# A change to a kernel

A Trainium2 kernel in raw Bass. Each change is traced through the code before it is run; then its result is given, and at the end why.

## The inputs

From the reference program:

~~~python
D_MODEL = 1024
BATCH = 1
SEQ = 256
DEPTH = 2
CHUNK = 64
CONV_W = 512
CONV_K = 31
SGU_W = 512
SGU_GROUPS = 4
SGU_CHUNK = 128
ATTN_HEADS = 8
ATTN_HEAD_DIM = 64
ATTN_W = ATTN_HEADS * ATTN_HEAD_DIM
ATTN_LEFT_CHUNKS = 8
ATTN_BAND = (ATTN_LEFT_CHUNKS + 1) * CHUNK
REL_MIN = -(CHUNK - 1)
REL_MAX = 128
N_REL = REL_MAX - REL_MIN + 1
N_BRANCH = 3
N_IN = 2 * CONV_W + 2 * SGU_W + 3 * ATTN_W + N_BRANCH * D_MODEL
D_FF = 2816
N_EXPERTS = 8
TOP_K = 2
D_FF_EXPERT = 3584
N_DENSE = (DEPTH + 1) // 2
N_MOE = DEPTH // 2
EPS = 1e-6
NEG_INF = -1e30
kernel_name = "hybrid_conv_sgu_chunkattn_moe_trunk"
_drawn_inputs = setup_inputs
def setup_inputs(seed: int = 0) -> dict:
    key = jax.random.key(seed)
    ks = iter(jax.random.split(key, 32))
    def nrm(shape, scale):
        return jax.random.normal(next(ks), shape, jnp.float32) * scale
    L, D = DEPTH, D_MODEL
    return {
        "x": nrm((BATCH, SEQ, D), 1.0),
        "mix_norm_g": 1.0 + nrm((L, D), 0.02),
        "w_in": nrm((L, D, N_IN), D ** -0.5),
        "b_gate": nrm((L, N_BRANCH * D), 0.02),
        "conv_dw_w": nrm((L, CONV_K, CONV_W), CONV_K ** -0.5),
        "conv_dw_b": nrm((L, CONV_W), 0.02),
        "conv_ln_g": 1.0 + nrm((L, CONV_W), 0.02),
        "conv_ln_b": nrm((L, CONV_W), 0.02),
        "conv_out_w": nrm((L, CONV_W, D), CONV_W ** -0.5),
        "sgu_ln_g": 1.0 + nrm((L, SGU_W), 0.02),
        "sgu_ln_b": nrm((L, SGU_W), 0.02),
        "sgu_ws": nrm((L, SGU_GROUPS, SGU_CHUNK, SGU_CHUNK), SGU_CHUNK ** -0.5),
        "sgu_bs": 1.0 + nrm((L, SGU_GROUPS, SGU_CHUNK), 0.02),
        "sgu_out_w": nrm((L, SGU_W, D), SGU_W ** -0.5),
        "attn_rel_bias": nrm((L, ATTN_HEADS, N_REL), 0.1),
        "attn_out_w": nrm((L, ATTN_W, D), ATTN_W ** -0.5),
        "w_out": nrm((L, D, D), D ** -0.5),
        "ffn_norm_g": 1.0 + nrm((L, D), 0.02),
        "ffn_w_gate": nrm((N_DENSE, D, D_FF), D ** -0.5),
        "ffn_w_up": nrm((N_DENSE, D, D_FF), D ** -0.5),
        "ffn_w_down": nrm((N_DENSE, D_FF, D), D_FF ** -0.5),
        "moe_router": nrm((N_MOE, D, N_EXPERTS), D ** -0.5),
        "moe_w_gate": nrm((N_MOE, N_EXPERTS, D, D_FF_EXPERT), D ** -0.5),
        "moe_w_up": nrm((N_MOE, N_EXPERTS, D, D_FF_EXPERT), D ** -0.5),
        "moe_w_down": nrm((N_MOE, N_EXPERTS, D_FF_EXPERT, D), D_FF_EXPERT ** -0.5),
        "final_norm_g": 1.0 + nrm((D,), 0.02),
    }
def setup_inputs(seed=0):
    import zlib
    import numpy as np
    out = dict(_drawn_inputs(seed))
    spreads = {}
    factors = {'b_gate': 4.015, 'attn_rel_bias': 3.887, 'final_norm_g': 2.814}
    for name, (base, spread) in spreads.items():
        noise = np.random.default_rng([zlib.crc32(name.encode()), seed]).standard_normal(out[name].shape)
        drawn = base * np.exp(spread * noise) if base else spread * noise
        out[name] = __import__('jax').numpy.asarray(drawn.astype(out[name].dtype))
    for name, factor in factors.items():
        out[name] = (out[name] * factor).astype(out[name].dtype)
    return out
~~~

## The kernel

This version passes the check below. Parts that the changes do not touch are left out, as marked.

~~~python
from contextlib import ExitStack
import concourse.bass as bass
from concourse import mybir
F32 = mybir.dt.float32
F32R = mybir.dt.float32r
I32 = mybir.dt.int32
U32 = mybir.dt.uint32
ACT = mybir.ActivationFunctionType
ALU = mybir.AluOpType
AX = mybir.AxisListType
P = 128
D, T, L = 1024, 256, 2
KD, NT = D // P, T // P
CW, TAPS, CG = 512, 31, 4
HEADS, HD = 8, 64
CHUNK, N_REL = 64, 192
FT = 2816 // P
NE, FE = 8, 3584
NJ = FE // 512
# ... lines 20 to 22 left out
UNIT = 1024
RAW, SPLIT, AHEAD = 12, 6, 5
MIX_UNITS, FFN_UNITS, MOE_UNITS = 72, 3 * FT, 12 * NJ
MIX_A, FFN_A = 44, 2 * FT
MIX_BASE = [0, MIX_UNITS + FFN_UNITS]
FFN_BASE = MIX_UNITS
MOE_BASE = MIX_BASE[1] + MIX_UNITS
# ... lines 30 to 32 left out
Y_USES = 9
BRANCH_UNIT = [28, 40, 52]
BRANCH_GATE = [8, 0, 16]
SLOT_OF_HEAD = [28 + 2 * h for h in range(HEADS)]
C_MIXG, C_GATEB, C_CONVW, C_CONVB, C_LNG, C_LNB, C_FFNG = 0, 8, 32, 156, 160, 164, 168
C_LAYER = 176
def at(constant, turn, stride):
    return constant if turn is None else turn * stride + constant
class Order:
    def __init__(self, eng, sem):
        self.eng, self.sem, self.n, self.turn, self.stride = eng, sem, 0, None, 0
    def value(self, back=0):
        return at(self.n - back, self.turn, self.stride)
    def mark(self, ins):
        ins.then_inc(self.sem, 1)
        self.n += 1
    def link(self, ins):
        self.mark(ins)
        self.eng.wait_ge(self.sem, self.value())
# ... lines 52 to 57 left out
def trunk(nc, x, w_in, conv_out_w, sgu_out_w, attn_out_w, w_out, ffn_w_gate, ffn_w_up, ffn_w_down,
          moe_router, moe_w_gate, moe_w_up, moe_w_down, params, sgu_ln_g, sgu_ln_b, sgu_wsT, sgu_bs,
          rel_reversed, ffn_norm_g, final_norm_g, out):
    with ExitStack() as ctx:
        def sb(name, shape, dt=F32):
            return ctx.enter_context(nc.sbuf_tensor(name, shape, dt))
        def sem(name):
            return ctx.enter_context(nc.semaphore(name))
        raw = sb("raw", [P, RAW, UNIT])
# ... lines 67 to 77 left out
        conv_hi, conv_lo = quarter(br_ab, 2, 4), quarter(br_ab, 3, 4)
        attn_hi, attn_lo = quarter(br_c, 0, 4), quarter(br_c, 1, 4)
# ... lines 80 to 97 left out
        cacc = sb("cacc", [P, CG, T])
# ... lines 99 to 103 left out
        csq = um
        qT = sb("qT", [P, 4, T])
        kT = sb("kT", [P, 4, T])
        v_att = sb("v_att", [P, NT, ATTN_W := HEADS * HD])
# ... lines 108 to 110 left out
        S = probs[:, 0:768].rearrange("p (b n) -> p b n", b=2)
        pT = probs[:, 768:1536].rearrange("p (b n) -> p b n", b=2)
# ... lines 113 to 127 left out
        small = sb("small", [P, 64])
# ... lines 129 to 139 left out
        iota_i = v_att[:, 1, 128:256].bitcast(I32)
# ... lines 141 to 143 left out
        weight = sb("weight", [P, NT, NE + 1])
        sel = sb("sel", [P, 2, NE])
        scratch = nc.dram_tensor("rel_rows", (L, HEADS, 384), F32).ap()
        bank = [ctx.enter_context(nc.psum_tensor(f"bank{n}", [P, 512], F32)) for n in range(8)]
        raw_loaded = [sem(f"raw_loaded{n}") for n in range(RAW)]
# ... lines 149 to 155 stand in the diff
            sem("rel_in"), sem("rel_out"), sem("bias_in"), sem("bias_ready"))
        bias_turned, bias_read = sem("bias_turned"), sem("bias_read")
        sumsq, xn_ready, xt_made, xt_hi, xt_lo = (
            sem("sumsq"), sem("xn_ready"), sem("xt_made"), sem("xt_hi"), sem("xt_lo"))
        first_tile_made, h_ready = sem("first_tile_made"), sem("h_ready")
        conv_v, conv_p = sem("conv_v"), sem("conv_p")
        tap_made, tap_added = sem("tap_made"), sem("tap_added")
        mean_made, centred, squared, var_made, conv_norm, conv_act, conv_y, conv_hi_s, conv_lo_s = (
            sem("mean_made"), sem("centred"), sem("squared"), sem("var_made"), sem("conv_norm"),
            sem("conv_act"), sem("conv_y"), sem("conv_hi"), sem("conv_lo"))
        vn_ready, mix_made, um_ready, um_hi, um_lo = (
            sem("vn_ready"), sem("mix_made"), sem("um_ready"), sem("um_hi"), sem("um_lo"))
        s_made, s_read, s_max, s_exp, p_ready, pt_made, pt_read, o_made, o_hi, o_lo = (
            sem("s_made"), sem("s_read"), sem("s_max"), sem("s_exp"), sem("p_ready"),
            sem("pt_made"), sem("pt_read"), sem("o_made"), sem("o_hi"), sem("o_lo"))
        mrg_ready, mrg_hi_s, mrg_lo_s = sem("mrg_ready"), sem("mrg_hi"), sem("mrg_lo")
        fh_hi_s, fh_lo_s = sem("fh_hi"), sem("fh_lo")
        wide_loaded, xg_ready, tok_hi_s, tok_lo_s, route_read = (
            sem("wide_loaded"), sem("xg_ready"), sem("tok_hi"), sem("tok_lo"), sem("route_read"))
        router_in, route_const, logits_made, gap_ready, gap_exp, chosen_ready, rank_made, flag_ready = (
            sem("router_in"), sem("route_const"), sem("logits_made"), sem("gap_ready"), sem("gap_exp"),
            sem("chosen_ready"), sem("rank_made"), sem("flag_ready"))
        pick_ready, gathered, slots_a, slots_v = (
            sem("pick_ready"), sem("gathered"), sem("slots_a"), sem("slots_v"))
        pickT_made, pickT_read = sem("pickT_made"), sem("pickT_read")
# ... lines 181 to 193 stand in the diff
                if u >= RAW:
                    sp.wait_ge(lo_made, at(u - RAW + 1, turn, 12))
                dst = raw[:, u % RAW, :]
# ... lines 197 to 203 stand in the diff
                u = base
                def columns(c):
                    nonlocal u
# ... lines 207 to 237 left out
            def load_ffn(f, turn=None, down=True):
                u = FFN_BASE + (2 + 3 * (f - 1) if f else 0)
                c = at(f * P, turn, 4 * P)
                load(u, KD, wg[:, :, bass.ds(c, P)], turn)
                load(u + 1, KD, wu[:, :, bass.ds(c, P)], turn)
# ... lines 243 to 260 stand in the diff
                        one(1, dn[:, 4 * j + k:4 * j + k + 1, :])
                for j in range(NJ):
                    for w in (g, up):
                        for k in range(0, KD, 2):
                            one(2, w[:, k:k + 2, j * 512:(j + 1) * 512])
                    if j:
                        down(j - 1)
                down(NJ - 1)
            load_mix(0)
            load_ffn(0, down=False)
            with sp.Fori(0, 5) as turn:
                for f in range(1, 5):
                    load_ffn(f, turn)
            load_ffn(FT - 1)
            load(FFN_BASE + FFN_UNITS - 1, 1, wd[FT - 1])
# ... lines 276 to 289 stand in the diff
                sp.dma_start(o[i], xn_tok[:, i, :]).then_inc(out_stored, 16)
            sp.wait_ge(out_stored, 16 * NT)
        @block.scalar
        def _(act):
            order = Order(act, act_step)
            def split_hi(u, turn=None, stride=12):
                act.wait_ge(raw_loaded[u % RAW], at(16 * (u // RAW + 1), turn, 16 * stride // RAW))
                if u >= SPLIT or turn is not None:
                    act.wait_ge(unit_used, at(u - SPLIT + 1, turn, stride))
                act.activation(whi[:, u % SPLIT, :], raw[:, u % RAW, :], ACT.Copy).then_inc(hi_made, 1)
# ... lines 300 to 306 stand in the diff
                                   accum_out=small[:, i:i + 1]).then_inc(sumsq, 1)
            def norm_hi(n, gain):
                for k in range(KD):
                    act.wait_ge(xt_made, 4 * n + k // 2 + 1)
                    act.activation(xT_hi[:, k, :], bank[4 + k // 2][:, (k % 2) * T:(k % 2 + 1) * T],
                                   ACT.Copy, scale=gain[:, k:k + 1]).then_inc(xt_hi, 1)
            def mix(layer):
                base, heads, y0 = MIX_BASE[layer], HEADS * layer, Y_USES * layer
# ... lines 315 to 317 left out
                def tap(k):
                    if k == 0:
                        act.wait_ge(a_read[1], uses0 + 4)
                    if k >= 3:
                        act.wait_ge(tap_added, (TAPS - 1) * layer + k - 2)
                    for c in (2, 3):
                        dst = tap_prod[:, k % 2, c - 2, :] if k else cacc[:, c, :]
                        act.activation(dst, cin[:, c, k:k + T], ACT.Copy,
                                       scale=pcol(layer, C_CONVW + TAPS * c + k)).then_inc(tap_made, 1)
                taps_done = 0
                for u in range(MIX_UNITS):
# ... lines 329 to 339 left out
                    elif 8 <= u < 12:
                        used(u)
                        act.activation(uT[:, u - 8, :], bank[u % 2][:, 0:T], ACT.Gelu).then_inc(a_read[u % 2], 1)
# ... lines 343 to 346 left out
                    elif 16 <= u < 24:
                        used(u)
                        dst = (qT if u < 20 else kT)[:, u % 4, :]
                        act.activation(dst, bank[u % 2][:, 0:T], ACT.Copy).then_inc(a_read[u % 2], 1)
                    elif u == 27:
                        used(u)
                        for i in range(NT):
                            act.activation(v_att[:, i, :], bank[2 + i][:, :], ACT.Copy).then_inc(y_read[i], 1)
                    if 20 <= u < 24:
                        act.wait_ge(bias_turned, 4 * layer + u - 19)
                        act.activation(bias_t[:, 2 * (u - 20):2 * (u - 20) + 2, :],
                                       bank[4 + u % 2][:, :].rearrange("p (a t) -> p a t", a=2),
                                       ACT.Copy).then_inc(bias_read, 1)
                    if u == 19:
                        act.wait_ge(um_ready, layer + 1)
                        act.activation(sgu_hi, um, ACT.Copy).then_inc(um_hi, 1)
                    for b in range(3):
                        g = u - BRANCH_UNIT[b]
                        if 0 <= g < 12 and g % 3 < 2:
                            m, yi = 2 * (g // 3) + g % 3, 4 * b + g // 3
                            parity = m % 2
                            if yi >= 2:
                                act.wait_ge(y_read[yi % 2], y0 + 3 + yi // 2)
                            used(u)
# ... lines 371 to 393 stand in the diff
                            act.wait_ge(s_max, heads + hd + 1)
                            for q, (a, b) in enumerate(((0, 256), (256, 384))):
                                act.activation(S[:, hd % 2, a:b], S[:, hd % 2, a:b], ACT.Exp,
                                               bias=small[:, 8 + 2 * (hd % 2) + q:9 + 2 * (hd % 2) + q],
                                               accum_out=small[:, 12 + 2 * (hd % 2) + q:13 + 2 * (hd % 2) + q])\
                                   .then_inc(s_exp, 1)
                        if u == s + 3:
                            act.wait_ge(pt_made, heads + hd + 1)
                            if hd >= 2:
                                act.wait_ge(o_made, heads + hd - 1)
# ... lines 404 to 410 stand in the diff
                        act.activation(mrg_hi[:, 2 * pair:2 * pair + 2, :], merged[:, 2 * pair:2 * pair + 2, :],
                                       ACT.Copy, scale=0.5).then_inc(mrg_hi_s, 1)
            def ffn_silu(f, turn=None):
                u = FFN_BASE + (2 + 3 * (f - 1) if f else 0)
                act.wait_ge(unit_used, at(u + 1, turn, 12))
                if f >= 2 or turn is not None:
                    act.wait_ge(a_read[1], at(FFN_A_BASE // 2 + f - 1, turn, 4))
                act.activation(f_sl[:, f % 2, :], bank[0][:, 0:T], ACT.Silu).then_inc(a_read[0], 1)
            def ffn_hi(f, turn=None):
# ... lines 420 to 422 left out
                act.activation(fh_hi[:, f % 2, :], f_h[:, f % 2, :], ACT.Copy).then_inc(fh_hi_s, 1)
# ... lines 424 to 430 left out
            def expert(rnd, e):
                u0 = MOE_BASE + MOE_UNITS * NE * rnd
                for k in range(MOE_UNITS):
# ... lines 434 to 437 left out
                    if j < NJ and q == 3:
                        c = NJ * (NE * rnd) + j
                        act.wait_ge(unit_used, at(u0 + k + 1, e, MOE_UNITS))
                        act.wait_ge(a_read[1], at(MOE_A_USES + c, e, NJ))
                        act.activation(e_sl, bank[0][:, :], ACT.Silu).then_inc(a_read[0], 1)
                    if j == 1 and q == 8:
                        act.wait_ge(pickT_made, at(NE * rnd + 1, e, 1))
                        act.activation(pickT, bank[7][:, 0:T], ACT.Copy).then_inc(pickT_read, 1)
# ... lines 446 to 455 left out
            def gather_read(n, e=None, rounds=(0, 2)):
                for r in rounds:
                    act.wait_ge(gathered, at(4 * n + r + 1, e, 4))
                    act.activation(slot_parts[r // 2][:, 0:4, :], bank[3][:, :], ACT.Copy).then_inc(slots_a, 1)
# ... lines 460 to 462 left out
            act.wait_ge(par_loaded, 16)
# ... lines 464 to 481 left out
            for i in range(NT):
                act.wait_ge(xg_ready, i + 1)
                act.activation(tok_hi[:, i, :], xn_tok[:, i, :], ACT.Copy).then_inc(tok_hi_s, 1)
            for k in range(4):
                act.wait_ge(xt_made, 4 * 3 + k + 1)
                act.activation(routeT[:, 2 * k:2 * k + 2, :], bank[4 + k][:, :].rearrange("p (a t) -> p a t", a=2),
                               ACT.Copy).then_inc(route_read, 1)
            act.wait_ge(gap_ready, 2)
            act.activation(small[:, 24:26], small[:, 20:22], ACT.Exp).then_inc(gap_exp, 1)
            gather_read(0)
            with act.Fori(0, NE) as e:
                expert(0, e)
            act.wait_ge(flag_ready, 1)
            again = act.value_load(flag[0:1, 0:1], min_val=0, max_val=1)
            with act.If(again > 0):
                gather_read(9)
# ... lines 498 to 504 stand in the diff
        def _(dve):
            order = Order(dve, dve_step)
            def split_lo(u, turn=None, stride=12):
                dve.wait_ge(hi_made, at(u + 1, turn, stride))
                dve.tensor_tensor(wlo[:, u % SPLIT, :], raw[:, u % RAW, :], whi[:, u % SPLIT, :],
                                  ALU.subtract).then_inc(lo_made, 1)
            def newton(v, y, t):
                order.link(dve.tensor_tensor(t, y, y, ALU.mult))
                order.link(dve.scalar_tensor_tensor(t, t, -0.5, v, ALU.mult, ALU.mult))
                order.link(dve.scalar_tensor_tensor(y, t, 1.5, y, ALU.add, ALU.mult))
            def rsqrt_steps(order, sums, scale, ready=None):
                last = [0, 0]
                def step(i, k):
# ... lines 518 to 520 left out
                    if k:
                        dve.wait_ge(order.sem, last[i])
# ... lines 523 to 540 left out
                dve.wait_ge(order.sem, last[0])
# ... lines 542 to 563 left out
            def add_to_h(number, last_unit):
                for i in range(NT):
# ... lines 566 to 569 left out
                    for n in range(2):
                        part = h[:, i, n * 512:(n + 1) * 512]
                        ins = dve.tensor_tensor(part, bank[4 + 2 * i + n][:, :], part, ALU.add)
# ... lines 573 to 576 left out
            def mix(layer):
                base, heads, y0 = MIX_BASE[layer], HEADS * layer, Y_USES * layer
# ... lines 579 to 581 left out
                def tap(n):
# ... lines 583 to 585 left out
                    dve.wait_ge(dve_step, order.value(0 if k == TAPS else 1))
                    if k < TAPS:
                        src, w = cin[:, c, k:k + T], pcol(layer, C_CONVW + TAPS * c + k)
# ... lines 589 to 593 left out
                    else:
                        dve.tensor_scalar(cacc[:, c, :], cacc[:, c, :], 0.5, pcol(layer, C_CONVB + c),
                                          ALU.mult, ALU.add).then_inc(conv_v, 1)
                taps_done = 0
                for u in range(MIX_UNITS):
                    split_lo(base + u + AHEAD)
                    if u < 8 and u % 2:
                        c = u // 2
                        dve.wait_ge(a_read[0], uses0 + c + 1)
                        used(u)
# ... lines 604 to 610 stand in the diff
                        for i in range(NT):
                            dve.wait_ge(y_read[i], y0 + 1)
                            order.link(dve.bn_stats(small[:, 48:54], v_tok[:, i, :]))
                            order.link(dve.bn_aggr(small[:, 28 + 2 * i:30 + 2 * i], small[:, 48:54]))
                        dve.wait_ge(sgu_par, 64 * (layer + 1))
                        var = [small[:, 29 + 2 * i:30 + 2 * i] for i in range(NT)]
                        for i in rsqrt_steps(order, var, 1.0):
                            v = v_tok[:, i, :]
                            order.link(dve.tensor_scalar(v, v, small[:, 28 + 2 * i:29 + 2 * i],
                                                         rms[:, i:i + 1], ALU.subtract, ALU.mult))
                            order.link(dve.tensor_tensor(v, v, ln_gb[:, 0, :], ALU.mult))
                            dve.tensor_tensor(v, v, ln_gb[:, 1, :], ALU.add).then_inc(vn_ready, 1)
                    if u == 18:
                        dve.wait_ge(mix_made, layer + 1)
                        for g in range(4):
                            src = bank[2 + g // 2][:, (g % 2) * T:(g % 2 + 1) * T].rearrange("p (n t) -> p n t", n=2)
                            dst = um[:, g, :].rearrange("p (n t) -> p n t", n=2)
                            ins = dve.tensor_tensor(dst, src, bs_b[:, g:g + 1, :].to_broadcast([P, 2, P]), ALU.add)
# ... lines 629 to 633 left out
                        dve.tensor_tensor(um, um, uT[:, :, :], ALU.mult).then_inc(um_ready, 1)
# ... lines 635 to 637 left out
                    for hd in range(HEADS):
                        s, two, par2 = SLOT_OF_HEAD[hd], hd % 2, 2 * (hd % 2)
                        if u == s:
                            dve.wait_ge(s_made, heads + hd + 1)
                            dve.wait_ge(bias_read, 4 * (layer + 1))
                            if hd >= 2:
                                dve.wait_ge(pt_made, heads + hd - 1)
                            order.mark(dve.scalar_tensor_tensor(S[:, two, 0:256], bank[4][:, 0:256], HD ** -0.5,
                                                                bias_t[:, hd, :], ALU.mult, ALU.add))
                            dve.scalar_tensor_tensor(S[:, two, 256:384], bank[4][:, 256:384], HD ** -0.5,
                                                     bias_t[:, hd, P:], ALU.mult, ALU.add).then_inc(s_read, 1)
                            dve.wait_ge(s_read, heads + hd + 1)
                            for q, (a, b) in enumerate(((0, 256), (256, 384))):
# ... lines 651 to 654 left out
                                else:
                                    order.mark(ins)
                        if u == s + 1:
                            dve.wait_ge(s_exp, 2 * (heads + hd + 1))
                            order.link(dve.reciprocal(small[:, 16 + par2:18 + par2], small[:, 12 + par2:14 + par2]))
                            for q, (a, b) in enumerate(((0, 256), (256, 384))):
                                dve.tensor_scalar(S[:, two, a:b], S[:, two, a:b],
                                                  small[:, 16 + par2 + q:17 + par2 + q], None, ALU.mult)\
# ... lines 663 to 669 stand in the diff
                        dve.tensor_tensor(cacc[:, :, :], cacc[:, :, :],
                                          bank[5][:, 0:T].unsqueeze(1).to_broadcast([P, CG, T]),
                                          ALU.subtract).then_inc(centred, 1)
                    if u == 34:
                        dve.wait_ge(var_made, layer + 1)
                        v_st, y_st, t_st = stat[:, 0, :], stat[:, 1, :], stat[:, 2, :]
                        order.link(dve.tensor_scalar(v_st, bank[5][:, T:2 * T], EPS, None, ALU.add))
                        order.link(dve.tensor_scalar(y_st.bitcast(I32), v_st.bitcast(I32), -0.5, RSQRT_SEED,
                                                     ALU.mult, ALU.add))
                        newton(v_st, y_st, t_st)
                    if u == 36:
                        newton(v_st, y_st, t_st)
# ... lines 682 to 688 stand in the diff
                    if u == 40:
                        dve.wait_ge(conv_hi_s, layer + 1)
                        dve.scalar_tensor_tensor(conv_lo, cacc[:, :, :], 0.5, conv_hi, ALU.mult, ALU.subtract)\
                           .then_inc(conv_lo_s, 1)
                    for b in range(3):
                        g = u - BRANCH_UNIT[b]
                        if 0 <= g < 12 and g % 3 == 2:
# ... lines 696 to 701 left out
                            dst = merged[:, 2 * pair:2 * pair + 2, :]
# ... lines 703 to 707 left out
                            if b:
                                dve.wait_ge(y_read[yi % 2], y0 + 3 + yi // 2 + 1)
                                ins = dve.tensor_tensor(dst, dst, tmp, ALU.add)
# ... lines 711 to 740 left out
            def build_pick(n, e=None):
# ... lines 742 to 745 left out
                for i in range(NT):
                    c = bass.ds(at(0 if e is None else 1, e, 1), 1)
                    ins = dve.tensor_scalar(pick[:, i, :], iota, slot[:, i, c], chosen[:, i, c],
                                            ALU.is_equal, ALU.mult)
# ... lines 750 to 753 left out
                    dve.tensor_copy(slot_parts[r // 2][:, 4:8, :],
                                    bank[6][:, :].rearrange("p (k s) -> p k s", k=4)).then_inc(slots_v, 1)
            def expert_lo(rnd, e, j):
# ... lines 757 to 767 stand in the diff
                u0 = MOE_BASE + MOE_UNITS * NE * rnd
                for k in range(MOE_UNITS):
# ... lines 770 to 778 stand in the diff
                        c = NJ * NE * rnd + j
                        dve.wait_ge(unit_used, at(u0 + k + 1, e, MOE_UNITS))
                        dve.wait_ge(a_read[0], at(MOE_A_USES + c + 1, e, NJ))
                        dve.tensor_tensor(e_h, e_sl, bank[1][:, :], ALU.mult).then_inc(a_read[1], 1)
                    if j == 2 and q == 0:
                        build_pick(9 * rnd + 1, e)
                    if j == NJ - 1 and q == 7:
                        gather_read(9 * rnd + 1, e, (1,))
                        expert_lo(rnd, e, NJ - 1)
                        gather_read(9 * rnd + 1, e, (3,))
                for n in range(2):
                    dve.wait_ge(ye_hi_s, at(2 * NE * rnd + n + 1, e, 2))
                    part = slice(n * 512, (n + 1) * 512)
                    dve.tensor_tensor(ye_lo[:, part], bank[4 + n][:, :], ye_hi[:, part], ALU.subtract)\
                       .then_inc(ye_lo_s, 1)
            dve.wait_ge(par_loaded, 16)
            dve.tensor_scalar(par_half[:, :], par[:, :], 0.5, None, ALU.mult).then_inc(par_ready, 1)
# ... lines 796 to 840 left out
            for i in range(NT):
                for r in range(2):
                    order.link(dve.tensor_scalar(sel[:, r, :], iota[:, 0:NE], top[:, i, r:r + 1], None, ALU.is_equal))
                dve.tensor_tensor(chosen[:, i, 0:NE], sel[:, 0, :], sel[:, 1, :], ALU.add).then_inc(chosen_ready, 1)
                order.link(dve.tensor_scalar(sel[:, 1, :], sel[:, 1, :], small[:, 42 + i:43 + i], None, ALU.mult))
                order.link(dve.scalar_tensor_tensor(weight[:, i, 1:NE + 1], sel[:, 0, :], small[:, 38 + i:39 + i],
                                                    sel[:, 1, :], ALU.mult, ALU.add))
            dve.wait_ge(rank_made, 1)
            order.link(dve.tensor_copy(rank[:, :, 0:NE], bank[3][:, 16:32].rearrange("p (i e) -> p i e", i=2)))
            order.link(dve.tensor_reduce(small[:, 44:45], bank[3][:, 32:40], AX.X, ALU.max))
            order.link(dve.tensor_scalar(small[:, 45:46], small[:, 44:45], float(P), None, ALU.is_gt))
            dve.tensor_copy(flag[:, :], small[:, 45:46]).then_inc(flag_ready, 1)
            def experts(rnd):
                order.link(dve.tensor_scalar(slot[:, :, :], rank[:, :, :], float(-P * rnd), None, ALU.add))
                build_pick(9 * rnd)
# ... lines 856 to 869 stand in the diff
                dve.scalar_tensor_tensor(xn_tok[:, i, :], h[:, i, :], rms[:, i:i + 1], g_fin_b,
                                         ALU.mult, ALU.mult).then_inc(out_ready, 1)
        @block.tensor
        def _(pe):
            def unit(u, view, turn=None, stride=12):
                pe.wait_ge(lo_made, at(u + 1, turn, stride))
                return [w[:, u % SPLIT, :].rearrange("p (k n) -> p k n", k=view) for w in (whi, wlo)]
            def product(out_ap, a, b, first, last):
# ... lines 878 to 896 left out
            def mix(layer):
                base, heads, y0 = MIX_BASE[layer], HEADS * layer, Y_USES * layer
# ... lines 899 to 931 left out
                def y_unit(u, b, pair):
                    yi = 4 * b + pair
                    w = unit(base + u, 4)
                    pe.wait_ge([um_lo, conv_lo_s, o_lo][b], [layer + 1, layer + 1, 4 * layer + 4][b])
# ... lines 936 to 950 left out
                def scores(hd):
# ... lines 952 to 956 left out
                    if heads + hd:
                        pe.wait_ge(s_read, heads + hd)
# ... lines 959 to 961 left out
                def turn_p(hd):
                    pe.wait_ge(p_ready, 2 * (heads + hd + 1))
                    if heads + hd:
                        pe.wait_ge(pt_read, heads + hd)
                    for n, c in enumerate((256, 0, 128)):
                        ins = pe.transpose(bank[6][:, n * P:(n + 1) * P], S[:, hd % 2, c:c + P], ident[:, :])
                    ins.then_inc(pt_made, 1)
                def head_out(hd):
# ... lines 970 to 980 stand in the diff
                        ins = pe.matmul(bank[5][:, c0:c0 + T], ones[:, :], src[:, c, :], start=c == 0, stop=c == 3)
                    return ins
                def turn_bias(r):
# ... lines 984 to 988 left out
                def extras(u):
# ... lines 990 to 993 left out
                    if u == 32:
                        pe.wait_ge(conv_v, 2 * (layer + 1))
                        pe.wait_ge(conv_p, 2 * (layer + 1))
                        channel_mean(cacc, 0).then_inc(mean_made, 1)
                    if u == 34:
                        pe.wait_ge(squared, layer + 1)
                        channel_mean(csq, T).then_inc(var_made, 1)
                    for hd in range(HEADS):
                        if u == SLOT_OF_HEAD[hd]:
                            scores(hd)
                        if u == SLOT_OF_HEAD[hd] + 3:
                            turn_p(hd)
                        if u == SLOT_OF_HEAD[hd] + 5:
                            head_out(hd)
                for u in range(12):
                    a_unit(u)
                v_units(12, 0)
                for u in range(16, 24):
                    a_unit(u)
# ... lines 1013 to 1036 left out
            def ffn_up(f, turn=None):
                u = FFN_BASE + (2 + 3 * (f - 1) if f else 0)
                for b in range(2):
# ... lines 1040 to 1043 left out
                    turned(bank[b][:, 0:T], w, 0, [xT_hi, xT_lo], KD).then_inc(unit_used, 1)
            def ffn_down(f, u, turn=None, first=False, last=False):
                w = unit(u, 1, turn)
                pe.wait_ge(fh_lo_s, at(f + 1, turn, 4))
                by_token(f % 2, w, [fh_hi, fh_lo], first, last).then_inc(unit_used, 1)
# ... lines 1049 to 1051 left out
            def gather(n, e, rounds):
                for r in rounds:
                    pe.wait_ge(pick_ready, at(2 * n + 2, e, 2))
                    if r % 2 == 0 and (n or e is not None or r):
                        pe.wait_ge(slots_a, at(2 * n + r // 2, e, 2))
                    if r % 2 == 1 and (n or e is not None or r > 1):
                        pe.wait_ge(slots_v, at(2 * n + r // 2, e, 2))
                    src, b = (tok_hi, tok_lo)[r // 2], bank[3] if r % 2 == 0 else bank[6]
                    for q in range(4):
                        k = 4 * (r % 2) + q
                        for i in range(NT):
# ... lines 1063 to 1077 stand in the diff
                    nonlocal u
                    u += 1
                    return unit(u - 1, view, e, MOE_UNITS)
                def turn_hidden(j):
                    pe.wait_ge(a_read[1], at(MOE_A_USES + NJ * NE * rnd + j + 1, e, NJ))
# ... lines 1083 to 1085 left out
                def down(j):
                    for k in range(4):
                        w = take(1)
                        if k == 0:
                            pe.wait_ge(eh_lo_s, at(NJ * NE * rnd + j + 1, e, NJ))
# ... lines 1091 to 1097 left out
                for j in range(NJ):
                    for b in range(2):
                        pe.wait_ge(a_read[b], at(MOE_A_USES + NJ * NE * rnd + j, e, NJ))
# ... lines 1101 to 1106 left out
                            ins.then_inc(unit_used, 1)
                            if b == 0 and q == 0 and j:
                                turn_hidden(j - 1)
                        if j == 0:
# ... lines 1111 to 1126 stand in the diff
            pe.wait_ge(consts, 3)
            norm_turn(0)
            mix(0)
            norm_turn(1)
            ffn_up(0)
            ffn_up(1)
            ffn_down(0, FFN_BASE + 4, first=True)
            with pe.Fori(0, 5) as turn:
# ... lines 1135 to 1152 left out
            pe.matmul(bank[3][:, 24:32], upper, chosen[:, 1, 0:NE], start=False, stop=True)
            pe.matmul(bank[3][:, 32:40], ones1, chosen[:, 0, 0:NE], start=True, stop=False)
            pe.matmul(bank[3][:, 32:40], ones1, chosen[:, 1, 0:NE], start=False, stop=True).then_inc(rank_made, 1)
            pe.wait_ge(tok_lo_s, 2)
# ... lines 1157 to 1175 stand in the diff
            pool.dma_start(par[:, :], params).then_inc(par_loaded, 16)
            order.mark(pool.memset(ident[:, :], 0.0))
            order.mark(pool.memset(anti[:, :], 0.0))
# ... lines 1179 to 1207 left out
            def conv_taps(layer):
                for k in range(1, TAPS):
                    pool.wait_ge(tap_made, 2 * (TAPS * layer + k + 1))
                    if k > 1:
                        pool.wait_ge(tap_added, (TAPS - 1) * layer + k - 1)
# ... lines 1213 to 1244 left out
    for layer in range(L):
# ... lines 1246 to 1270 left out
~~~

## The check

Each version is built for the chip and then run in the instruction-level simulator with its race detector on. The run must end, and the outputs must be finite and agree with the reference within bounds. A version can fail by a data race, a semaphore race, a deadlock, NaN or inf, wrong values, a read of memory that it has not written, or a refusal by the build. The simulator fills memory that was never written with NaN and refuses most reads of bytes that still belong to an earlier tile. The race detector takes semaphore waits and drains, with what follows from them, as order. Queue order serves between TensorE's matmuls and transposes, except in the row-tile case below; on another engine it does not order a compute instruction's write after an earlier compute instruction's read, whatever the distance. It also counts as data races, when nothing orders them, two engines on one PSUM bank and 32-partition quadrant, reads included; two matmuls from different row tiles of one tiling mode into one bank and quadrant; and two Pool instructions in which different Q7 cores both read or both write the same 16 partitions, the cores being counted from each operand's start partition. A wait on an engine's compute instruction covers its earlier compute instructions. Most reads of SBUF or PSUM bytes last written under another tensor's name are refused, padding included.

## Change 1, to the kernel above

~~~diff
--- before.py
+++ after.py
@@ -149,7 +149,7 @@
         hi_made, lo_made, unit_used = sem("hi_made"), sem("lo_made"), sem("unit_used")
         a_read = [sem("bank0_read"), sem("bank1_read")]
         y_read = [sem("bank2_read"), sem("bank3_read")]
-        x_loaded, par_loaded = sem("x_loaded"), sem("par_loaded")
+        x_loaded, par_loaded = [sem("x_loaded0"), sem("x_loaded1")], sem("par_loaded")
         consts, par_ready = sem("consts"), sem("par_ready")
         sgu_par, sgu_mask = sem("sgu_par"), sem("sgu_mask")
         rel_in, rel_out, bias_in, bias_ready = (
@@ -181,13 +181,16 @@
         eh_made, eh_hi_s, eh_lo_s = sem("eh_made"), sem("eh_hi"), sem("eh_lo")
         ye_hi_s, ye_lo_s, spread, spread_read = (
             sem("ye_hi"), sem("ye_lo"), sem("spread"), sem("spread_read"))
-        moe_done, final_step, out_ready, out_stored = (
-            sem("moe_done"), sem("final_step"), sem("out_ready"), sem("out_stored"))
+        last_spread, last_spread_read = sem("last_spread"), sem("last_spread_read")
+        final_step, out_ready, out_stored = sem("final_step"), sem("out_ready"), sem("out_stored")
         act_step, dve_step, pool_step = sem("act_step"), sem("dve_step"), sem("pool_step")
         block = ctx.enter_context(nc.Block())
         def pcol(layer, c, n=1, half=False):
             a = layer * C_LAYER + c
             return (par_half if half else par)[:, a:a + n]
+        def head_pair(hd):
+            c = (hd // 2 % 2) * T
+            return bank[7][:, c:c + T]
         @block.sync
         def _(sp):
             def load(u, view, src, turn=None):
@@ -197,7 +200,8 @@
                 if view > 1:
                     dst = dst.rearrange("p (k n) -> p k n", k=view)
                 sp.dma_start(dst, src).then_inc(raw_loaded[u % RAW], 16)
-            sp.dma_start(h[:, :, :], x.rearrange("b (i p) d -> p (b i) d", p=P)).then_inc(x_loaded, 16)
+            for i in range(NT):
+                sp.dma_start(h[:, i, :], x[0, i * P:(i + 1) * P, :]).then_inc(x_loaded[i], 16)
             def load_mix(layer):
                 base = MIX_BASE[layer]
                 w = w_in[layer].rearrange("(k p) n -> p k n", p=P)
@@ -243,18 +247,16 @@
                 if down:
                     src = wd[bass.ds(at(f - 1, turn, 4), 1)].rearrange("a p n -> (a p) n")
                     load(u + 2, 1, src, turn)
-            def load_expert(rnd, e, first=0, end=MOE_UNITS):
+            def load_expert(rnd, e):
                 u = MOE_BASE + MOE_UNITS * NE * rnd
                 g = moe_w_gate[0].rearrange("e (k p) n -> e p k n", p=P)[bass.ds(e, 1)].rearrange("a p k n -> (a p) k n")
                 up = moe_w_up[0].rearrange("e (k p) n -> e p k n", p=P)[bass.ds(e, 1)].rearrange("a p k n -> (a p) k n")
                 dn = moe_w_down[0].rearrange("e (f p) n -> e p f n", p=P)[bass.ds(e, 1)].rearrange("a p f n -> (a p) f n")
-                start = u
                 def one(view, src):
                     nonlocal u
-                    if first <= u - start < end:
-                        sp.wait_ge(lo_made, at(u - RAW + 1, e, MOE_UNITS))
-                        dst = raw[:, u % RAW, :]
-                        sp.dma_start(dst.rearrange("p (k n) -> p k n", k=view), src).then_inc(raw_loaded[u % RAW], 16)
+                    sp.wait_ge(lo_made, at(u - RAW + 1, e, MOE_UNITS))
+                    dst = raw[:, u % RAW, :]
+                    sp.dma_start(dst.rearrange("p (k n) -> p k n", k=view), src).then_inc(raw_loaded[u % RAW], 16)
                     u += 1
                 def down(j):
                     for k in range(4):
@@ -276,14 +278,18 @@
             load_mix(1)
             with sp.Fori(0, NE) as e:
                 load_expert(0, e)
-            load_expert(1, 0, end=AHEAD)
+            def no_units(rnd):
+                for u in range(MOE_BASE + MOE_UNITS * NE * rnd, MOE_BASE + MOE_UNITS * NE * rnd + AHEAD):
+                    sp.wait_ge(lo_made, u - RAW + 1)
+                    sp.dma_start(raw[0:1, u % RAW, 0:P], params[0:1, 0:P]).then_inc(raw_loaded[u % RAW], 16)
             sp.wait_ge(flag_ready, 1)
             again = sp.value_load(flag[0:1, 0:1], min_val=0, max_val=1)
             with sp.If(again > 0):
-                load_expert(1, 0, first=AHEAD)
-                with sp.Fori(1, NE) as e:
+                with sp.Fori(0, NE) as e:
                     load_expert(1, e)
-                load_expert(2, 0, end=AHEAD)
+                no_units(2)
+            with sp.If(again < 1):
+                no_units(1)
             o = out.rearrange("b (i p) d -> (b i) p d", p=P)
             for i in range(NT):
                 sp.wait_ge(out_ready, i + 1)
@@ -300,7 +306,7 @@
             def norm_sums(n):
                 for i in range(NT):
                     if n == 0:
-                        act.wait_ge(x_loaded, 16)
+                        act.wait_ge(x_loaded[i], 16)
                     else:
                         act.wait_ge(h_ready, 2 * (n - 1) + i + 1)
                     act.activation(xn_tok[:, i, :], h[:, i, :], ACT.Square,
@@ -371,23 +377,6 @@
                             act.activation(gate_t[:, yi % 2, m % 2, :], bank[parity][:, 0:T], ACT.Tanh,
                                            scale=0.5, bias=pcol(layer, C_GATEB + BRANCH_GATE[b] + m, half=True))\
                                .then_inc(a_read[parity], 1)
-                    if u == 33:
-                        act.wait_ge(centred, layer + 1)
-                        act.activation(csq, cacc[:, :, :], ACT.Square).then_inc(squared, 1)
-                    if u == 37:
-                        act.wait_ge(conv_norm, layer + 1)
-                        for c in range(CG):
-                            order.mark(act.activation(csq[:, c, :], cacc[:, c, :], ACT.Tanh,
-                                                      scale=pcol(layer, C_LNG + c, half=True),
-                                                      bias=pcol(layer, C_LNB + c, half=True)))
-                        act.wait_ge(act_step, order.value())
-                        for c in range(CG):
-                            act.activation(cacc[:, c, :], cacc[:, c, :], ACT.Identity,
-                                           scale=pcol(layer, C_LNG + c), bias=pcol(layer, C_LNB + c))\
-                               .then_inc(conv_act, 1)
-                    if u == 39:
-                        act.wait_ge(conv_y, layer + 1)
-                        act.activation(conv_hi, cacc[:, :, :], ACT.Copy, scale=0.5).then_inc(conv_hi_s, 1)
                     for hd in range(HEADS):
                         s = SLOT_OF_HEAD[hd]
                         if u == s:
@@ -404,7 +393,25 @@
                             act.activation(pT[:, hd % 2, :], bank[6][:, 0:384], ACT.Copy).then_inc(pt_read, 1)
                         if u == s + 5 and hd % 2:
                             act.wait_ge(o_made, heads + hd + 1)
-                            act.activation(attn_hi[:, hd // 2, :], bank[7][:, 0:T], ACT.Copy).then_inc(o_hi, 1)
+                            act.activation(attn_hi[:, hd // 2, :], head_pair(hd), ACT.Copy).then_inc(o_hi, 1)
+                    if u == 33:
+                        act.wait_ge(centred, layer + 1)
+                        act.activation(csq, cacc[:, :, :], ACT.Square).then_inc(squared, 1)
+                    if u == 37:
+                        act.wait_ge(conv_norm, layer + 1)
+                        for c in range(CG):
+                            order.mark(act.activation(csq[:, c, :], cacc[:, c, :], ACT.Tanh,
+                                                      scale=pcol(layer, C_LNG + c, half=True),
+                                                      bias=pcol(layer, C_LNB + c, half=True)))
+                    if u == 38:
+                        act.wait_ge(act_step, order.value())
+                        for c in range(CG):
+                            act.activation(cacc[:, c, :], cacc[:, c, :], ACT.Identity,
+                                           scale=pcol(layer, C_LNG + c), bias=pcol(layer, C_LNB + c))\
+                               .then_inc(conv_act, 1)
+                    if u == 40:
+                        act.wait_ge(conv_y, layer + 1)
+                        act.activation(conv_hi, cacc[:, :, :], ACT.Copy, scale=0.5).then_inc(conv_hi_s, 1)
                     if u >= BRANCH_UNIT[2] and (u - BRANCH_UNIT[2]) % 3 == 2 and u < 64:
                         pair = (u - BRANCH_UNIT[2]) // 3
                         act.wait_ge(mrg_ready, 4 * layer + pair + 1)
@@ -498,7 +505,7 @@
                 with act.Fori(0, NE) as e:
                     expert(1, e)
             for i in range(NT):
-                act.wait_ge(moe_done, 1)
+                act.wait_ge(last_spread_read, 2 * i + 2)
                 act.activation(xn_tok[:, i, :], h[:, i, :], ACT.Square,
                                accum_out=small[:, i:i + 1]).then_inc(sumsq, 1)
         @block.vector
@@ -604,7 +611,8 @@
                         dve.scalar_tensor_tensor(cin[:, c, TAPS - 1:], sig[:, c % 2, :], 1.0, bank[1][:, 0:T],
                                                  ALU.add, ALU.mult).then_inc(a_read[1], 1)
                     if u >= 4 and taps_done < 2 * (TAPS + 1):
-                        for _ in range(min(2 + u % 2, 2 * (TAPS + 1) - taps_done)):
+                        pace = 0 if u == 15 else 1 if 12 <= u <= 18 else 3
+                        for _ in range(min(pace, 2 * (TAPS + 1) - taps_done)):
                             tap(taps_done)
                             taps_done += 1
                     if u == 15:
@@ -663,7 +671,7 @@
                                    .then_inc(p_ready, 1)
                         if u == s + 6 and two:
                             dve.wait_ge(o_hi, (heads + hd + 1) // 2)
-                            dve.tensor_tensor(attn_lo[:, hd // 2, :], bank[7][:, 0:T], attn_hi[:, hd // 2, :],
+                            dve.tensor_tensor(attn_lo[:, hd // 2, :], head_pair(hd), attn_hi[:, hd // 2, :],
                                               ALU.subtract).then_inc(o_lo, 1)
                     if u == 32:
                         dve.wait_ge(mean_made, layer + 1)
@@ -682,7 +690,7 @@
                         newton(v_st, y_st, t_st)
                         dve.tensor_tensor(cacc[:, :, :], cacc[:, :, :],
                                           stat[:, 1:2, :].to_broadcast([P, CG, T]), ALU.mult).then_inc(conv_norm, 1)
-                    if u == 38:
+                    if u == 39:
                         dve.wait_ge(conv_act, CG * (layer + 1))
                         dve.scalar_tensor_tensor(cacc[:, :, :], csq, 1.0, cacc[:, :, :], ALU.add, ALU.mult)\
                            .then_inc(conv_y, 1)
@@ -757,11 +765,11 @@
                 dve.wait_ge(eh_hi_s, at(NJ * NE * rnd + j + 1, e, NJ))
                 dve.tensor_tensor(eh_lo, bank[2][:, :].rearrange("p (k s) -> p k s", k=4), eh_hi,
                                   ALU.subtract).then_inc(eh_lo_s, 1)
-            def spread_add(n, q, e=None):
+            def spread_add(n, q, e):
                 i, half = divmod(q, 2)
                 dve.wait_ge(spread, at(4 * n + q + 1, e, 4))
                 part = h[:, i, half * 512:(half + 1) * 512]
-                c = bass.ds(at(0, e, 1), 1) if e is not None else slice(NE, NE + 1)
+                c = bass.ds(at(0, e, 1), 1)
                 dve.scalar_tensor_tensor(part, bank[6 + q % 2][:, :], weight[:, i, c], part,
                                          ALU.mult, ALU.add).then_inc(spread_read, 1)
             def expert(rnd, e):
@@ -770,9 +778,9 @@
                     split_lo(u0 + k + AHEAD, e, MOE_UNITS)
                     j, q = (0, k) if k < 8 else ((k - 8) // 12 + 1, (k - 8) % 12)
                     if j == 0 and q in (4, 5):
-                        spread_add(9 * rnd, q - 4, e)
+                        spread_add(NE * rnd, q - 4, e)
                     if j == 1 and q in (0, 1):
-                        spread_add(9 * rnd, q + 2, e)
+                        spread_add(NE * rnd, q + 2, e)
                     if 0 < j < NJ and q == 2:
                         expert_lo(rnd, e, j - 1)
                     if j < NJ and q == 7:
@@ -856,14 +864,19 @@
                 gather_read(9 * rnd)
                 with dve.Fori(0, NE) as e:
                     expert(rnd, e)
-                for q in range(4):
-                    spread_add(9 * rnd + NE, q)
             experts(0)
             dve.wait_ge(flag_ready, 1)
             again = dve.value_load(flag[0:1, 0:1], min_val=0, max_val=1)
             with dve.If(again > 0):
+                order.link(dve.tensor_copy(weight[:, :, 0:1], weight[:, :, NE:NE + 1]))
                 experts(1)
-            dve.memset(small[:, 46:47], 0.0).then_inc(moe_done, 1)
+            for q in range(4):
+                i, half = divmod(q, 2)
+                dve.wait_ge(last_spread, q + 1)
+                part = h[:, i, half * 512:(half + 1) * 512]
+                ins = dve.scalar_tensor_tensor(part, bank[6 + q % 2][:, :], weight[:, i, NE:NE + 1], part,
+                                               ALU.mult, ALU.add)
+                ins.then_inc(last_spread_read, 1)
             last = Order(dve, final_step)
             sums = [small[:, i:i + 1] for i in range(NT)]
             for i in rsqrt_steps(last, sums, 1.0 / D, lambda i: dve.wait_ge(sumsq, 2 * 4 + i + 1)):
@@ -970,11 +983,11 @@
                     r = slice(64 * (hd % 2), 64 * (hd % 2) + 64)
                     pe.wait_ge(pt_read, heads + hd + 1)
                     pe.wait_ge(y_read[1], y0 + 3)
-                    if heads + hd > 1:
-                        pe.wait_ge(o_lo, (heads + hd) // 2)
+                    if heads + hd > 3:
+                        pe.wait_ge(o_lo, (heads + hd) // 2 - 1)
                     c = slice(hd * HD, (hd + 1) * HD)
-                    pe.matmul(bank[7][r, 0:T], v_att[:, 0, c], pT[:, hd % 2, 0:T], start=True, stop=False)
-                    pe.matmul(bank[7][r, P:T], v_att[:, 1, c], pT[:, hd % 2, T:384], start=False, stop=True)\
+                    pe.matmul(head_pair(hd)[r, :], v_att[:, 0, c], pT[:, hd % 2, 0:T], start=True, stop=False)
+                    pe.matmul(head_pair(hd)[r, P:T], v_att[:, 1, c], pT[:, hd % 2, T:384], start=False, stop=True)\
                       .then_inc(o_made, 1)
                 def channel_mean(src, c0):
                     for c in range(CG):
@@ -1063,15 +1076,15 @@
                             ins = pe.matmul(b[:, q * P:(q + 1) * P], src[:, i, k * P:(k + 1) * P],
                                             pick[:, i, :], start=i == 0, stop=i == NT - 1)
                     ins.then_inc(gathered, 1)
-            def spread_round(n, q, e=None):
+            def spread_round(n, q, e=None, done=(spread, spread_read)):
                 i, half = divmod(q, 2)
                 c = slice(half * 512, (half + 1) * 512)
                 if q >= 2:
-                    pe.wait_ge(spread_read, at(4 * n + q - 1, e, 4))
+                    pe.wait_ge(done[1], at(4 * n + q - 1, e, 4))
                 for s, y in enumerate((ye_hi, ye_lo)):
                     ins = pe.matmul(bank[6 + q % 2][:, :], pickT[:, i * P:(i + 1) * P], y[:, c],
                                     start=s == 0, stop=s == 1)
-                ins.then_inc(spread, 1)
+                ins.then_inc(done[0], 1)
             def expert(rnd, e):
                 u = MOE_BASE + MOE_UNITS * NE * rnd
                 def take(view):
@@ -1111,16 +1124,17 @@
                             if b == 0:
                                 pe.wait_ge(ye_lo_s, at(2 * NE * rnd + 1, e, 2))
                                 pe.wait_ge(pickT_read, at(NE * rnd + 1, e, 1))
-                            spread_round(9 * rnd, 2 * b, e)
-                            spread_round(9 * rnd, 2 * b + 1, e)
+                            spread_round(NE * rnd, 2 * b, e)
+                            spread_round(NE * rnd, 2 * b + 1, e)
                     if j == 1:
-                        pe.wait_ge(spread_read, at(4 * (9 * rnd) + 4, e, 4))
+                        pe.wait_ge(spread_read, at(4 * NE * rnd + 4, e, 4))
                         for i in range(NT):
                             ins = pe.transpose(bank[7][:, i * P:(i + 1) * P], pick[:, i, :].bitcast(F32), ident[:, :])
                         ins.then_inc(pickT_made, 1)
+                    if j == NJ - 1:
+                        gather(9 * rnd + 1, e, (0, 1))
                     if j:
                         down(j - 1)
-                gather(9 * rnd + 1, e, (0, 1))
                 turn_hidden(NJ - 1)
                 gather(9 * rnd + 1, e, (2, 3))
                 down(NJ - 1)
@@ -1157,19 +1171,19 @@
             pe.wait_ge(flag_ready, 1)
             def experts(rnd):
                 if rnd:
-                    pe.wait_ge(spread_read, 4 * 9 * rnd)
+                    pe.wait_ge(spread_read, 4 * NE * rnd)
                 gather(9 * rnd, None, range(4))
                 with pe.Fori(0, NE) as e:
                     expert(rnd, e)
                 pe.wait_ge(ye_lo_s, 2 * NE * (rnd + 1) + 1)
                 pe.wait_ge(pickT_read, NE * (rnd + 1) + 1)
                 pe.wait_ge(slots_v, 2 * 9 * (rnd + 1))
-                for q in range(4):
-                    spread_round(9 * rnd + NE, q)
             experts(0)
             again = pe.value_load(flag[0:1, 0:1], min_val=0, max_val=1)
             with pe.If(again > 0):
                 experts(1)
+            for q in range(4):
+                spread_round(0, q, done=(last_spread, last_spread_read))
         @block.gpsimd
         def _(pool):
             order = Order(pool, pool_step)
~~~

### Trace

1. The diff, in order.
 - `x_loaded` becomes two semaphores, and x is loaded per token tile into `h[:, i, :]`.
 - `moe_done` goes. `last_spread` and `last_spread_read` arrive.
 - `head_pair(hd)` picks bank 7 columns 0:256 or 256:512 by pair parity.
 - SP: `load_expert` loses its `first`/`end` range, and `no_units` issues five small dummy loads.
 - ACT: `norm_sums` waits per tile. The conv steps move behind the head steps, and two move to u=38 and u=40. The `attn_hi` source becomes `head_pair`. The final Square waits on `last_spread_read`.
 - DVE: new tap pace, `attn_lo` source, conv_y at u=39, spread numbering by NE, the copy of `weight` column NE to column 0, and the final adds.
 - PE: the `o_lo` wait in `head_out` is one pair looser. Spread numbering changes, the gather of rounds (0, 1) moves before `down(NJ-2)`, and the last spread moves after the If.

2. x load. Does each reader wait for its own tile? Tile i brings 16 on `x_loaded[i]`, and ACT waits for that before it reads `h[:, i, :]`. `x[0, i*P:(i+1)*P, :]` is [128, 1024], as is the destination. One DMA per semaphore leaves no mixed count. Other readers of h in the first norm are in left-out lines.

3. Tap pace. Is the convolution complete by u=32? 64 steps are needed. u=4..11 give 24, 12..14 give 3, 15 gives 0, 16..18 give 3, so 30 are done. From u=19 three each give 34 more by u=30. `conv_v` therefore reaches its count before DVE waits for `mean_made` at u=32.

4. Moved conv steps, tested as a cycle. ACT 37 waits for `conv_norm` from DVE 36, and ACT 38 gives `conv_act`. DVE 39 waits for that and gives `conv_y`, ACT 40 gives `conv_hi_s`, and DVE 40 gives `conv_lo_s`. PE needs that only at `y_unit` 42. ACT 40 first waits for `s_max` of hd=6, which DVE marks at u=40 before its wait on `conv_hi_s`. The chain moves forward only.

5. Bank 7. The old wait was `if heads + hd > 1: pe.wait_ge(o_lo, (heads + hd) // 2)`. The new one is `if heads + hd > 3: pe.wait_ge(o_lo, (heads + hd) // 2 - 1)`. Layer 0:
 - hd=0 and hd=1 write columns 0:256, rows 0:64 and 64:128, at PE u=33 and u=35.
 - hd=2 (u=37) writes `head_pair(2)[r, :]`, columns 256:512, rows 0:64, with no `o_lo` wait.
 - ACT reads pair 0 at u=35 (`s + 5`, hd=1). DVE reads pair 0 at u=36 (`s + 6`, hd=1) over all 128 partitions, columns 0:256.
 The bytes differ, but bank 7 and quadrants 0 and 1 are shared. The Trainium skill's PSUM page says that disjoint columns of one bank and quadrant still collide, reads included.

6. Is the ACT read ordered before PE's hd=2 write by another route? `head_out(2)` waits for `pt_read` 3. ACT issues that at u=35 (s=32, s+3), and in its ascending hd loop the hd=1 step (s+5=35) stands first. A wait on an engine's compute instruction covers its earlier compute instructions, so this read is covered.

7. Is the DVE read at u=36 ordered? PE's waits up to `head_out(2)`, each with its DVE source:
 - `lo_made` for unit 37 needs base+38, and `split_lo(base+u+AHEAD)` makes it at DVE u=32.
 - `scores(4)` at 36 waits for `s_read` 4, from DVE u=34 (hd=3).
 - `turn_p(3)` at 37 waits for `p_ready` 8, from DVE u=35. It also comes after `head_out(2)` in the hd loop.
 - `y_read[1] >= y0 + 3` is an early count.
 - `pt_read` 3 comes from ACT u=35. Its input passes through `p_ready` of hd=2, DVE u=33.
 - `var_made` at 34 is PE's own product, and PE has no printed wait on `conv_norm`.
 - Branch 0 `y_unit` waits for `um_lo`. The merge at DVE u=30 releases bank 2 for the y unit at 36.
 None reaches DVE's `attn_lo` subtraction. That stands at u=36 after `split_lo(base+41)`, which no PE step before unit 41 needs.

8. Could ACT carry it indirectly? ACT first depends on DVE 36 through `s_max` of hd=4 at ACT u=36 and `conv_norm` at ACT u=37. PE at 37 needs only ACT's `pt_read` from u=35, the early `y_read[1]` count and bank reads of earlier a-units: m=6 reuses bank 0, read for m=4 at ACT u=34. No edge comes back. Lines 936 to 961 and 1013 to 1036 are left out and are not guessed at; the printed waits leave the pair unordered.

9. The same shape later. hd=4 (PE u=41) waits for `o_lo` 1, which is pair 0 only, while DVE reads pair 1 at u=40. Again nothing printed orders that write against that read. Within a pair, hd=1's rows 64:128 are other quadrants than hd=0's, and ACT's read waits for `o_made`, DVE's for `o_hi`, which ACT's read gives. `start=True` clears bits only, so values in the other half stay: wrong sums are not the fault here.

10. Dummy units. For rnd=1 with flag 0, five loads fill the slots that the trailing `split_hi` and `split_lo` take. Each waits for `lo_made >= u - RAW + 1`, so the raw slot is free. Its unwritten part holds older finite data of `raw`. With flag 1, real units fill them and `no_units(2)` follows. Counts agree.

11. Spread counts. Each expert makes 4, so round 0 ends at 32, which equals `4 * NE * rnd` for rnd=1. If round 1 runs, its e=0 spread uses `weight` column 0, copied from column NE under `order.link`, which adds round 0's last expert. The last spread counts 1 to 4 on its own semaphores, with `slots_v` 18 freeing bank 6. ACT's Square for tile i waits for `last_spread_read` 2i+2, covering both halves of h.

12. Moved gather. At j=NJ-1 it follows the last gate and up products, so PE's reads of `slot_parts` precede `gathered`. `pick` was rebuilt at DVE j=2. No cycle shows.

13. Weighing. The relaxed `o_lo` wait treats two halves of bank 7 as separate buffers, but collisions go by bank and quadrant. PE's matmul for hd=2 is unordered with DVE's read of pair 0 in layer 0, well before the MoE changes run. Everything else traced closes. The forecast is a data race on bank 7, with left-out waits in the PE loop as the only doubt.

Verdict before the run: it fails with a data race (chance of passing: 8 in 100).

### Result

The version failed with a data race.

~~~text
PsumBankConflict: PSUM bank conflict (core 0): PE WRITE(bank7) and the earlier DVE READ(bank7) both use PSUM bank 7, partitions 0-31, and nothing orders them: the earlier instruction is DVE instruction #215 and engine PE is only synchronized with DVE instructions through #204.
Prior Instruction I-4336 : DVE TensorTensor wait:S[o_hi]>=1 out=[dt.float32r@br_c_set+1024:[[2048, 128], [1, 256]]] in=[dt.float32@bank7_set:[[512, 128], [1, 256]], dt.float32r@br_c_set:[[2048, 128], [1, 256]]] op=AluOpType.subtract  update:S[o_lo]++1
Current Instruction I-7491 :  PE Matmult wait:S[bank3_read]>=3 out=[dt.float32@bank7_set+256:[[512, 64], [1, 256]]] in=[dt.float32@probs_set+768:[[1536, 128], [1, 256]], dt.float32@v_att_set+128:[[1024, 128], [1, 64]]] start_tensor_calc=True stop_tensor_calc=False tile_size=(128, 64) tile_position=(0, 0) 
~~~

## Trying a fix

Step 7 found it: DVE #215 is the pair-0 `attn_lo` read of bank 7; the PE write at `bank7_set+256` from `v_att_set+128` is hd=2, and PE is synchronized through #204. Step 9 gives the same slip; the former `o_lo` count mends both.

~~~diff
--- before.py
+++ after.py
@@ -984,6 +984,6 @@
                     pe.wait_ge(pt_read, heads + hd + 1)
                     pe.wait_ge(y_read[1], y0 + 3)
-                    if heads + hd > 3:
-                        pe.wait_ge(o_lo, (heads + hd) // 2 - 1)
+                    if heads + hd > 1:
+                        pe.wait_ge(o_lo, (heads + hd) // 2)
                     c = slice(hd * HD, (hd + 1) * HD)
                     pe.matmul(head_pair(hd)[r, :], v_att[:, 0, c], pT[:, hd % 2, 0:T], start=True, stop=False)
~~~

PE at u=37 waits for `o_lo` 1 from DVE u=36, and at u=41 for 2 from DVE u=40, placed before DVE's wait on `conv_hi_s`. Each read precedes the next pair's write, across the layer boundary too, and the printed waits run forward. `head_pair` stays. The main risk is a second fault hidden behind this early one: the moved gather, the spread counts or the dummy loads, where left-out lines matter. Chance of passing: 86 in 100.

The patched version passed the check.

The run confirms that the restored `o_lo` wait leaves no fault that this check finds; it does not test the layer boundary or the pair at u=40 and 41 alone, and the patched version was not run on a chip. The patch cures the race. It gives up the overlap of one pair's write with the previous pair's read, so the column halves of `head_pair` stay but buy none.

## Why change 1 failed

The deciding rule stands in the check and on the Trainium skill's PSUM page: two engines that nothing orders conflict on one bank and 32-partition quadrant, reads included, even at disjoint columns. Column halves on the same quadrants are therefore no double buffer between two engines. Before the change, `(heads + hd) // 2` made each pair's writes wait for the last reader of the pair before.

A chip would be harmed when the two overlap: the page measured `PSUM_COLLISION`, status 1004, and wrong data for colliding readers. This kernel on a chip: not run.

The trace in hindsight. The forecast was right. Step 5 decided it, by setting the missing `o_lo` wait for hd=2 against the bank and quadrant rule; steps 7 and 8 ruled out an indirect order by the printed waits. They left lines 936 to 961 and 1013 to 1036 open; the message settles that those add no order for this pair. Step 9's later pair is likely the same fault, but no run showed it, and the wait in the patched version orders it too. The patched version leaves the tap pace, the moved conv steps, the dummy loads, the spread counts and the moved gather as the change made them. Its pass bears out steps 3, 4 and 10 to 12 under this check, on the side of the flag that its inputs take.

To carry over. When a change double-buffers inside one PSUM bank and loosens a wait, check each reader against the next writer by bank and 32-partition quadrant, not by columns, and find the wait that covers the last reader.
